# Softmax normalisation moved from the attention output to the probabilities, with matching changes to semaphores, scratch layout and engine roles

A Trainium2 kernel in raw Bass, reviewed for correctness before it was run.

## The reference

~~~python
import jax, jax.numpy as jnp
from jax import lax
import numpy as np
D_MODEL = 1024
BATCH = 1
SEQ = 256
DEPTH = 1
DEC_BATCH = 1
DEC_SEQ = 32
PAST_LEN = 256
CHUNK = 64
Q_BLOCK = 128
ATT_WIDTH = D_MODEL // 2
HEAD_DIM = 64
N_HEADS = ATT_WIDTH // HEAD_DIM
IDX_HEADS = 8
IDX_DIM = 64
TOPK_MAX = 256
POOL_WIDTH = D_MODEL - ATT_WIDTH
POOL_WINDOWS = (2, 4, 8, 16)
POOL_GROUPS = 4
POOL_GROUP_WIDTH = POOL_WIDTH // POOL_GROUPS
POOL_PAST = 15
N_EXPERTS = 32
TOP_K = 4
D_FF = D_MODEL
SWIGLU_LIMIT = 7.0
SWIGLU_ALPHA = 1.702
LN_EPS = 1e-5
DEEPNORM_ALPHA = (2 * DEPTH) ** 0.25
DEEPNORM_BETA = (8 * DEPTH) ** -0.25
Q_OFF = 0
K_OFF = Q_OFF + N_HEADS * HEAD_DIM
V_OFF = K_OFF + HEAD_DIM
QI_OFF = V_OFF + HEAD_DIM
KI_OFF = QI_OFF + IDX_HEADS * IDX_DIM
WI_OFF = KI_OFF + IDX_DIM
U_OFF = WI_OFF + IDX_HEADS
IN_COLS = U_OFF + POOL_WIDTH
kernel_name = "hymba_dsa_pool_moe_deepnorm_stream"
def _layer_norm(x, g, b):
    xf = x.astype(jnp.float32)
    mu = jnp.mean(xf, axis=-1, keepdims=True)
    xc = xf - mu
    var = jnp.mean(xc * xc, axis=-1, keepdims=True)
    y = xc * lax.rsqrt(var + LN_EPS)
    return (y * g.astype(jnp.float32) + b.astype(jnp.float32)).astype(x.dtype)
def _split_proj(h, w_in):
    B, T, _ = h.shape
    p = h @ w_in
    q = p[..., Q_OFF:K_OFF].reshape(B, T, N_HEADS, HEAD_DIM)
    k = p[..., K_OFF:V_OFF]
    v = p[..., V_OFF:QI_OFF]
    qi = p[..., QI_OFF:KI_OFF].reshape(B, T, IDX_HEADS, IDX_DIM)
    ki = p[..., KI_OFF:WI_OFF]
    wi = p[..., WI_OFF:U_OFF]
    u = p[..., U_OFF:IN_COLS]
    return q, k, v, qi, ki, wi, u
def _dsa_attend(q, wi, qi, q_pos, k_all, v_all, ki_all, k_pos, topk):
    idx_logits = jnp.einsum('bqhd,bld->bqhl', qi, ki_all).astype(jnp.float32) * (IDX_DIM ** -0.5)
    idx_w = wi.astype(jnp.float32) * (IDX_HEADS ** -0.5)
    score = jnp.einsum('bqh,bqhl->bql', idx_w, jax.nn.relu(idx_logits))
    visible = (k_pos[None, :] // CHUNK) <= (q_pos[:, None] // CHUNK)
    score = jnp.where(visible[None], score, -jnp.inf)
    _, sel = lax.top_k(score, topk)
    gather = jax.vmap(lambda rows, ids: rows[ids])
    k_sel = gather(k_all, sel)
    v_sel = gather(v_all, sel)
    sel_ok = (k_pos[sel] // CHUNK) <= (q_pos[None, :, None] // CHUNK)
    logits = jnp.einsum('bqhd,bqjd->bqhj', q, k_sel).astype(jnp.float32) * (HEAD_DIM ** -0.5)
    logits = jnp.where(sel_ok[:, :, None, :], logits, -jnp.inf)
    probs = jax.nn.softmax(logits, axis=-1).astype(v_sel.dtype)
    out = jnp.einsum('bqhj,bqjd->bqhd', probs, v_sel)
    return out.reshape(out.shape[0], out.shape[1], N_HEADS * HEAD_DIM)
def _dsa_prompt(q, wi, qi, k, v, ki, topk):
    B, S = q.shape[0], q.shape[1]
    nb = S // Q_BLOCK
    pos = jnp.arange(S, dtype=jnp.int32)
    def blocks(a):
        return jnp.moveaxis(a.reshape((B, nb, Q_BLOCK) + a.shape[2:]), 1, 0)
    def one_block(args):
        qb, wb, qib, pb = args
        return _dsa_attend(qb, wb, qib, pb, k, v, ki, pos, topk)
    out = lax.map(one_block, (blocks(q), blocks(wi), blocks(qi), pos.reshape(nb, Q_BLOCK)))
    return jnp.moveaxis(out, 0, 1).reshape(B, S, N_HEADS * HEAD_DIM)
def _pool_mix(u, prefix, pos, pool_w, pool_scale):
    B, T, C = u.shape
    P = prefix.shape[1]
    ext = jnp.concatenate([prefix, u], axis=1).astype(jnp.float32)
    cs = jnp.concatenate([jnp.zeros((B, 1, C), jnp.float32), jnp.cumsum(ext, axis=1)], axis=1)
    means = []
    for g, w in enumerate(POOL_WINDOWS):
        c0, c1 = g * POOL_GROUP_WIDTH, (g + 1) * POOL_GROUP_WIDTH
        wsum = cs[:, P + 1:P + 1 + T, c0:c1] - cs[:, P + 1 - w:P + 1 - w + T, c0:c1]
        count = jnp.minimum(w, pos + 1).astype(jnp.float32)
        means.append(wsum / count[None, :, None])
    diff = (jnp.concatenate(means, axis=-1) - u.astype(jnp.float32)).astype(u.dtype)
    diff = diff.reshape(B, T, POOL_GROUPS, POOL_GROUP_WIDTH)
    y = jnp.einsum('btgc,gcd->btgd', diff, pool_w).reshape(B, T, C)
    return y * pool_scale
def _moe(h, w_router, b_router, w1, b1, w2, b2):
    B, T, D = h.shape
    xt = h.reshape(B * T, D)
    logits = (xt @ w_router + b_router).astype(jnp.float32)
    top_val, top_idx = lax.top_k(logits, TOP_K)
    top_w = jax.nn.softmax(top_val, axis=-1)
    gates = jnp.einsum('nk,nke->ne', top_w, jax.nn.one_hot(top_idx, N_EXPERTS, dtype=jnp.float32)).astype(h.dtype)
    out = jnp.zeros_like(xt)
    for e in range(N_EXPERTS):
        gu = xt @ w1[e] + b1[e]
        gate = jnp.minimum(gu[:, :D_FF], SWIGLU_LIMIT)
        up = jnp.clip(gu[:, D_FF:], -SWIGLU_LIMIT, SWIGLU_LIMIT)
        act = (up + 1) * (gate * jax.nn.sigmoid(SWIGLU_ALPHA * gate))
        out = out + gates[:, e:e + 1] * (act @ w2[e] + b2[e])
    return out.reshape(B, T, D)
def _block_tail(h, att, pool, w_o, ln1_g, ln1_b, w_router, b_router, w1, b1, w2, b2, ln2_g, ln2_b):
    mix = jnp.concatenate([att, pool], axis=-1) @ w_o
    h1 = _layer_norm(DEEPNORM_ALPHA * h + mix, ln1_g, ln1_b)
    m = _moe(h1, w_router, b_router, w1, b1, w2, b2)
    return _layer_norm(DEEPNORM_ALPHA * h1 + m, ln2_g, ln2_b)
def setup_inputs(seed: int = 0) -> dict:
    key = jax.random.key(seed)
    ks = jax.random.split(key, 24)
    f32 = jnp.float32
    nrm = lambda k, shape: jax.random.normal(k, shape, f32)
    w_in = nrm(ks[7], (DEPTH, D_MODEL, IN_COLS)) * D_MODEL ** -0.5
    w_in = w_in.at[:, :, V_OFF:QI_OFF].multiply(DEEPNORM_BETA)
    return {
        'x_prompt': nrm(ks[0], (BATCH, SEQ, D_MODEL)),
        'x_sample': nrm(ks[1], (DEC_BATCH, DEC_SEQ, D_MODEL)),
        'cache_k': nrm(ks[2], (DEPTH, DEC_BATCH, PAST_LEN, HEAD_DIM)),
        'cache_v': nrm(ks[3], (DEPTH, DEC_BATCH, PAST_LEN, HEAD_DIM)),
        'cache_kidx': nrm(ks[4], (DEPTH, DEC_BATCH, PAST_LEN, IDX_DIM)),
        'state_pool': nrm(ks[5], (DEPTH, DEC_BATCH, POOL_PAST, POOL_WIDTH)),
        'ln0_g': 1.0 + 0.02 * nrm(ks[6], (D_MODEL,)),
        'ln0_b': 0.02 * nrm(ks[8], (D_MODEL,)),
        'w_in': w_in,
        'w_o': nrm(ks[9], (DEPTH, D_MODEL, D_MODEL)) * (D_MODEL ** -0.5) * DEEPNORM_BETA,
        'pool_w': nrm(ks[10], (DEPTH, POOL_GROUPS, POOL_GROUP_WIDTH, POOL_GROUP_WIDTH)) * POOL_GROUP_WIDTH ** -0.5,
        'pool_scale': 1.0 + 0.02 * nrm(ks[11], (DEPTH, POOL_WIDTH)),
        'ln1_g': 1.0 + 0.02 * nrm(ks[12], (DEPTH, D_MODEL)),
        'ln1_b': 0.02 * nrm(ks[13], (DEPTH, D_MODEL)),
        'w_router': nrm(ks[14], (DEPTH, D_MODEL, N_EXPERTS)) * D_MODEL ** -0.5,
        'b_router': 0.01 * nrm(ks[15], (DEPTH, N_EXPERTS)),
        'w1': nrm(ks[16], (DEPTH, N_EXPERTS, D_MODEL, 2 * D_FF)) * D_MODEL ** -0.5,
        'b1': 0.01 * nrm(ks[17], (DEPTH, N_EXPERTS, 2 * D_FF)),
        'w2': nrm(ks[18], (DEPTH, N_EXPERTS, D_FF, D_MODEL)) * (D_FF ** -0.5) * DEEPNORM_BETA,
        'b2': 0.01 * nrm(ks[19], (DEPTH, N_EXPERTS, D_MODEL)),
        'ln2_g': 1.0 + 0.02 * nrm(ks[20], (DEPTH, D_MODEL)),
        'ln2_b': 0.02 * nrm(ks[21], (DEPTH, D_MODEL)),
    }
def reference(x_prompt, x_sample, cache_k, cache_v, cache_kidx, state_pool, ln0_g, ln0_b, w_in, w_o,
              pool_w, pool_scale, ln1_g, ln1_b, w_router, b_router, w1, b1, w2, b2, ln2_g, ln2_b):
    hp = _layer_norm(x_prompt, ln0_g, ln0_b)
    hs = _layer_norm(x_sample, ln0_g, ln0_b)
    Bp, S = hp.shape[0], hp.shape[1]
    T = hs.shape[1]
    L_past = cache_k.shape[2]
    topk_p = min(TOPK_MAX, S // 4)
    topk_s = min(TOPK_MAX, (L_past + T) // 4)
    pos_p = jnp.arange(S, dtype=jnp.int32)
    pos_s = L_past + jnp.arange(T, dtype=jnp.int32)
    pos_all = jnp.arange(L_past + T, dtype=jnp.int32)
    kp_l, vp_l, kip_l, pp_l, ks_l, vs_l, kis_l, ps_l = [], [], [], [], [], [], [], []
    for l in range(DEPTH):
        tail = (w_o[l], ln1_g[l], ln1_b[l], w_router[l], b_router[l], w1[l], b1[l], w2[l], b2[l], ln2_g[l], ln2_b[l])
        qp, kp, vp, qip, kip, wip, up = _split_proj(hp, w_in[l])
        att_p = _dsa_prompt(qp, wip, qip, kp, vp, kip, topk_p)
        zero_prefix = jnp.zeros((Bp, POOL_PAST, POOL_WIDTH), up.dtype)
        pool_p = _pool_mix(up, zero_prefix, pos_p, pool_w[l], pool_scale[l])
        kp_l.append(kp)
        vp_l.append(vp)
        kip_l.append(kip)
        pp_l.append(jnp.concatenate([zero_prefix, up], axis=1)[:, -POOL_PAST:])
        hp = _block_tail(hp, att_p, pool_p, *tail)
        qs, kn, vn, qis, kin, wis, us = _split_proj(hs, w_in[l])
        k_all = jnp.concatenate([cache_k[l], kn], axis=1)
        v_all = jnp.concatenate([cache_v[l], vn], axis=1)
        ki_all = jnp.concatenate([cache_kidx[l], kin], axis=1)
        att_s = _dsa_attend(qs, wis, qis, pos_s, k_all, v_all, ki_all, pos_all, topk_s)
        pool_s = _pool_mix(us, state_pool[l], pos_s, pool_w[l], pool_scale[l])
        ks_l.append(kn)
        vs_l.append(vn)
        kis_l.append(kin)
        ps_l.append(jnp.concatenate([state_pool[l], us], axis=1)[:, -POOL_PAST:])
        hs = _block_tail(hs, att_s, pool_s, *tail)
    return (hp, hs, jnp.stack(kp_l), jnp.stack(vp_l), jnp.stack(kip_l), jnp.stack(pp_l),
            jnp.stack(ks_l), jnp.stack(vs_l), jnp.stack(kis_l), jnp.stack(ps_l))
_drawn_inputs = setup_inputs
def setup_inputs(seed=0):
    import zlib
    import numpy as np
    out = dict(_drawn_inputs(seed))
    spreads = {}
    factors = {'pool_scale': 3.45,
     'b_router': 3.426,
     'b1': 8.0,
     'b2': 8.0,
     'ln2_g': 2.946,
     'ln2_b': 2.749}
    for name, (base, spread) in spreads.items():
        noise = np.random.default_rng([zlib.crc32(name.encode()), seed]).standard_normal(out[name].shape)
        drawn = base * np.exp(spread * noise) if base else spread * noise
        out[name] = __import__('jax').numpy.asarray(drawn.astype(out[name].dtype))
    for name, factor in factors.items():
        out[name] = (out[name] * factor).astype(out[name].dtype)
    return out
~~~

## The kernel before

This version passed the check below.

Parts that the change does not touch are left out, as marked.

~~~python
from contextlib import ExitStack
import concourse.bass as bass
from concourse import mybir
F32 = mybir.dt.float32
F32R = mybir.dt.float32r
BF16 = mybir.dt.bfloat16
I32 = mybir.dt.int32
ALU = mybir.AluOpType
ACT = mybir.ActivationFunctionType
AX = mybir.AxisListType.X
P = 128
CHUNK = 64
HEAD_DIM = 64
N_HEADS = 8
POOL_PAST = 15
WINDOWS = (2, 4, 8, 16)
TOP_K = 4
LIMIT = 7.0
SWIGLU_ALPHA = 1.702
LN_EPS = 1e-5
RESIDUAL = 2.0 ** 0.25
HIDDEN_KEY = -1.0e30
TAKEN = -3.0e38
ROUND = 8388608.0
BLK = 64
def encoder_kernel(nc, ins, outs):
# ... lines 27 to 30 left out
    S, D = x_prompt.shape[1:]
    TS = x_sample.shape[1]
    PAST = cache_k.shape[2]
    NE = w_router.shape[2]
    F = w2.shape[2]
    IN = w_in.shape[2]
    KT = D // P
    TOK = S + TS
    NT = 3
    TOKP = NT * P
# ... lines 41 to 43 left out
    K_OFF = N_HEADS * HEAD_DIM
    QI_OFF = K_OFF + 2 * HEAD_DIM
    KI_OFF = QI_OFF + N_HEADS * HEAD_DIM
    U_OFF = KI_OFF + HEAD_DIM + N_HEADS
    KW = HEAD_DIM + N_HEADS
    LAST_BLK = -(-TOK // BLK)
    MAXM = TOK * TOP_K // BLK + 2
    MAXP = NE + MAXM
    SLOT = 2 * 2 * F
    NSLOT = 6
    WIDE_PAIR = 4
    UW = POOL_PAST + S + POOL_PAST + TS
    U_S = POOL_PAST + S
    with ExitStack() as ctx:
        def sb(name, shape, dt=F32):
            return ctx.enter_context(nc.sbuf_tensor(name, shape, dt))
        def sem(name):
            return ctx.enter_context(nc.semaphore(name))
# ... lines 62 to 103 left out
        BP = KT * D + NT * D
# ... lines 105 to 128 left out
        spare = ring[:, 2:6, :].rearrange("p s n -> p (s n)")
        qiT = carve(spare, 4 * TOK).rearrange("p (i t) -> p i t", i=4)
        kiT2 = carve(spare, S + PAST + TS)
        kvT = carve(spare, TOK)
        kwT = carve(spare, TOK)
        relu_sb = carve(spare, 4 * 288).rearrange("p (b h n) -> p b h n", b=2, h=2)
        cache_rows = carve(spare, 2 * P).rearrange("p (c d) -> p c d", c=2)
        assert used[0] <= SLOT
        used[0] = SLOT
        bias_f = carve(spare, 3 * F)[0:3 * NE, :]
        state_rows = carve(spare, 4 * P)[0:POOL_PAST, :]
        pool_w_sb = carve(spare, 4 * P).rearrange("p (g c) -> p g c", g=4)
        assert used[0] == 2 * SLOT
        qT = carve(spare, 4 * TOK).rearrange("p (i t) -> p i t", i=4)
        kT2 = carve(spare, S + PAST + TS)
        probsT = carve(spare, 2 * 8 * P)
        bias_round = probsT.bitcast(BF16)[0:2 * NE, 0:3 * F]
        head_of = carve(spare, N_HEADS * HEAD_DIM)[0:N_HEADS, :]
        cache_vr = carve(spare, 2 * HEAD_DIM).rearrange("p (c d) -> p c d", c=2)
        diffT = carve(spare, 4 * TOK).rearrange("p (g t) -> p g t", g=4)
        rcount = carve(spare, 4 * 16).rearrange("p (g n) -> p g n", g=4)
        probs = carve(spare, 8 * 288)
        invT = carve(spare, P)[0:N_HEADS, :]
        assert used[0] <= 4 * SLOT
        used[0] = 0
        xT = carve(area, KT * BLK).rearrange("p (k s) -> p k s", k=KT)
        pick = carve(area, NT * BLK).bitcast(BF16).rearrange("p (t h s) -> p t h s", t=NT, h=2)
        g_sb = carve(area, F // 2)
        u_sb = carve(area, F // 2)
# ... lines 158 to 167 left out
        ps = ctx.enter_context(nc.psum_tensor("ps", [P, 8, 512], F32))
# ... lines 169 to 225 left out
        qk_ps = sem("qk_ps")
        qk_used = sem("qk_used")
        max_ready = sem("max_ready")
        exp_done = sem("exp_done")
        probsT_ps = sem("probsT_ps")
        probsT_sb = sem("probsT_sb")
        inv_ready = sem("inv_ready")
        invT_ps = sem("invT_ps")
        invT_sb = sem("invT_sb")
        share_done = sem("share_done")
        share_sb = sem("share_sb")
        pv_ps = sem("pv_ps")
        att_ready = sem("att_ready")
        wo_ps = sem("wo_ps")
        h1T_ps = sem("h1T_ps")
        h1T_sb = sem("h1T_sb")
        router_ps = sem("router_ps")
# ... lines 243 to 320 left out
        def w1_part(e, s):
            return w1_v[e, s // 2, :, s % 2 * SLOT:(s % 2 + 1) * SLOT]
        def feature(k):
            return slice(k // 4 * 512 + k % 4, (k // 4 + 1) * 512, 4)
        def spot(k):
            return k % 4 * 2 + k // 4
        def quads(w, q):
            return w.rearrange("p (m c) -> p m c", c=4)[:, :, 2 * q:2 * q + 2]
        def proj_bank(i):
            return 4 + (i % 3 if i < 10 else i % 2)
        scored = [(t, pair) for pair in range(4) for t in range(2)] + [(2, pair) for pair in range(4)]
        def share_ps(t):
            return ps[:, 6, 0:4 * tiles[t][1]]
        def qk_bank(h):
            return ps[:, h % 3, :]
        block = ctx.enter_context(nc.Block())
        @block.sync
        def _(sp):
            for t in range(2):
# ... lines 340 to 374 left out
            for t in range(2):
                for off, dram in ((0, k_prompt), (HEAD_DIM, v_prompt), (P, kidx_prompt)):
                    sp.dma_start(dram[0, 0, t * P:(t + 1) * P, :],
                                 kv_rows[:, t, off:off + HEAD_DIM]).then_inc(rows_out, 16)
            for off, dram in ((0, k_sample), (HEAD_DIM, v_sample), (P, kidx_sample)):
                sp.dma_start(dram[0, 0], kv_rows[0:TS, 2, off:off + HEAD_DIM]).then_inc(rows_out, 16)
            sp.wait_ge(proj_ps, 10)
            sp.dma_start(w_o_sb, w_o[0].rearrange("(k p) n -> p k n", p=P)).then_inc(w_o_in, 16)
# ... lines 383 to 391 left out
            sp.dma_start(ring[:, 3, :], w1_part(0, 3)).then_inc(w_in_slot[3], 16)
            sp.wait_ge(pv_ps, NT)
            sp.wait_ge(att_ready, NT)
            sp.wait_ge(rows_out, 16 * 11)
            for h in range(2):
# ... lines 397 to 449 left out
        def _(pool):
            nc.gpsimd.memset(rows[:, 2, :], 0.0).then_inc(zero_rows, 1)
            nc.gpsimd.memset(ident[:, :], 0.0).then_inc(ident0, 1)
            pool.wait_ge(ident0, 1)
            nc.gpsimd.affine_select(out=ident[:, :], in_=ident[:, :], compare_op=ALU.not_equal, fill=1.0, base=0,
                                    pattern=[[-1, P]], channel_multiplier=1).then_inc(ident_ready, 1)
            nc.gpsimd.memset(before[:, :], 0.0).then_inc(before0, 1)
            pool.wait_ge(before0, 1)
            nc.gpsimd.affine_select(out=before[:, :], in_=before[:, :], compare_op=ALU.is_ge, fill=1.0, base=0,
                                    pattern=[[-1, P]], channel_multiplier=1).then_inc(const_ready, 1)
            nc.gpsimd.memset(ones_b[:, :], 1.0).then_inc(const_ready, 1)
            pool.wait_ge(ident_ready, 1)
            nc.gpsimd.tensor_copy(ident_b[:, :], ident[:, :]).then_inc(const_ready, 1)
            nc.gpsimd.memset(same_exp[:, NE:NE + 1], 0.0)
            nc.gpsimd.tensor_tensor(same_exp[:, 0:NE], ident[0:3 * NE, 0:NE], ident[0:3 * NE, NE:2 * NE],
                                    ALU.add).then_inc(same0, 1)
            pool.wait_ge(same0, 1)
            nc.gpsimd.tensor_tensor(same_exp[:, 0:NE], same_exp[:, 0:NE], ident[0:3 * NE, 2 * NE:3 * NE],
                                    ALU.add).then_inc(const_ready, 1)
            nc.gpsimd.memset(eps[:, :], LN_EPS)
            nc.gpsimd.memset(logits[:, :, :], 0.0).then_inc(const_ready, 1)
            nc.gpsimd.iota(iota_slot[:, :], [[1, (LAST_BLK + 1) * BLK]], base=0, channel_multiplier=0,
                           allow_small_or_imprecise_dtypes=True).then_inc(const_ready, 1)
            nc.gpsimd.iota(passes[:, 0:NE], [[1, NE]], base=0, channel_multiplier=0)
            nc.gpsimd.memset(passes[:, MAXP:MAXP + NE], 0)
            nc.gpsimd.iota(pass_no[:, :], [[0, 1]], base=0, channel_multiplier=1,
                           allow_small_or_imprecise_dtypes=True)
            nc.gpsimd.iota(rcount[:, :, :], [[0, 4], [1, 16]], base=1, channel_multiplier=0,
                           allow_small_or_imprecise_dtypes=True).then_inc(const_ready, 1)
            nc.gpsimd.memset(uext[:, :, 0:POOL_PAST], 0.0).then_inc(const_ready, 1)
            nc.gpsimd.tensor_copy(head_of.rearrange("q (h d) -> q h d", h=N_HEADS),
                                  ident[0:N_HEADS, 0:N_HEADS].unsqueeze(2)
                                  .broadcast_to([N_HEADS, N_HEADS, HEAD_DIM])).then_inc(const_ready, 1)
            pool.wait_ge(proj_sb, len(order))
            pool.wait_ge(stateT_sb, 1)
            pool.wait_ge(proj_ps, len(order))
            src, dst, step = uext, sums_a, 0
            for level in range(4):
                back = 1 << level
                a = 2 * back - 1
                nc.gpsimd.tensor_tensor(dst[:, level:4, a:UW], src[:, level:4, a:UW],
                                        src[:, level:4, a - back:UW - back], ALU.add).then_inc(pool_step, 1)
                step += 1
# ... lines 493 to 495 left out
            pool.wait_ge(proj_ps, len(order))
            nc.gpsimd.tensor_copy(bias_parts, bias_f).then_inc(bias_ready, 1)
            pool.wait_ge(ln_in[2], 32)
            with pool.Fori(WIDE_PAIR, last_wide(pool)) as i:
# ... lines 500 to 505 left out
            pool.wait_ge(scaled, 1)
            nc.gpsimd.tensor_tensor(out_acc[:, 0, :], out_acc[:, 0, :], ln2[:, 1, :], ALU.add).then_inc(result[0], 1)
        @block.tensor
        def _(pe):
            mm = nc.tensor.matmul
            tr = nc.tensor.transpose
            def rows_to_tokT(ready):
                for t, (t0, n, _) in enumerate(tiles):
# ... lines 514 to 522 left out
                    if t == 2:
                        last.then_inc(ready, 1)
            def keep_warm(n, bank=7):
                for _ in range(n):
                    mm(ps[:, bank, 0:P], ident[:, :], ident[:, :], start=True, stop=True)
# ... lines 528 to 595 left out
            def logits_of(t):
                t0, n, nk = tiles[t]
                k0 = 0 if t < 2 else S
                for h in range(N_HEADS):
                    done = N_HEADS * t + h
                    if h >= 3:
                        pe.wait_ge(qk_used, done - 2)
                    elif h == 0 and t >= 1:
                        pe.wait_ge(qk_used, done)
                    r = slice(h % 2 * HEAD_DIM, (h % 2 + 1) * HEAD_DIM)
                    mm(qk_bank(h)[0:n, 0:nk], qT[r, h // 2, t0:t0 + n], kT2[r, k0:k0 + nk],
                       start=True, stop=True).then_inc(qk_ps, 1)
            pe_groups = [0]
            def attend(t):
                t0, n, nk = tiles[t]
                nl = -(-nk // P)
                pe.wait_ge(exp_done, t + 1)
                if t >= 1:
                    pe.wait_ge(att_ready, t)
                for c in range(nl):
                    lw = min(P, nk - c * P)
                    for hg in range(2):
                        g = pe_groups[0]
                        if g >= 2:
                            pe.wait_ge(probsT_sb, g - 1)
                        for q in range(4):
                            h = 4 * hg + q
                            last = tr(ps[0:lw, 6 + g % 2, q * n:(q + 1) * n],
                                      probs[0:n, h * nk + c * P:h * nk + c * P + lw], ident[0:n, 0:n])
                        last.then_inc(probsT_ps, 1)
                        pe_groups[0] += 1
                keep_warm(3, bank=2)
                pe.wait_ge(probsT_sb, pe_groups[0])
                pe.wait_ge(inv_ready, t + 1)
                tr(ps[0:N_HEADS, 7, 0:n], row_inv[0:n, t, :], ident[0:n, 0:n]).then_inc(invT_ps, 1)
                if t == 0:
                    pe.wait_ge(const_ready, 9)
                pe.wait_ge(invT_sb, t + 1)
                for k in range(4):
                    last = mm(share_ps(t)[:, k * n:(k + 1) * n], head_of[:, k * P:(k + 1) * P], invT[:, 0:n],
                              start=True, stop=True)
                last.then_inc(share_done, 1)
                for c in range(nl):
                    lw = min(P, nk - c * P)
                    if t < 2:
                        v = kv_rows[0:lw, c, HEAD_DIM:P]
                    else:
                        v = cache_vr[0:lw, c, :] if c < 2 else kv_rows[0:lw, 2, HEAD_DIM:P]
                    pT = probsT[0:lw, c * N_HEADS * n:(c + 1) * N_HEADS * n].rearrange("p (k r n) -> p k r n", r=2, n=n)
                    for odd in range(2):
                        last = mm(ps[odd * HEAD_DIM:(odd + 1) * HEAD_DIM, 3, 0:4 * n].rearrange("p (k n) -> p k n", n=n),
                                  v, pT[:, :, odd, :], start=(c == 0), stop=(c == nl - 1))
                last.then_inc(pv_ps, 1)
            def mix(t, ks, start, stop):
                t0, n, _ = tiles[t]
                for k in ks:
                    for half in range(2):
# ... lines 653 to 681 left out
            pe.wait_ge(w_o_in, 16)
            pe.wait_ge(att_ready, 1)
            pe.wait_ge(qk_used, NT * N_HEADS)
            mix(0, att_ks, True, False)
            pe.wait_ge(small_in, 64)
# ... lines 687 to 696 left out
            mix(1, pool_ks, True, False)
            pe.wait_ge(att_ready, 2)
            mix(1, att_ks, False, True)
            def rows_to_ps(t, banks):
                _, n, _ = tiles[t]
                pe.wait_ge(ln_done, NT + t + 1)
                for j in range(KT):
                    dst = ps[:, banks[j // 4], (j % 4) * P:(j % 4) * P + n] if t < 2 \
                        else ps[:, banks[0], j * n:(j + 1) * n]
                    last = tr(dst, rows[0:n, t, j:D:KT], ident[0:n, 0:n])
                    if t < 2 and j % 4 == 3:
                        last.then_inc(h1T_ps, 1)
                if t == 2:
                    last.then_inc(h1T_ps, 1)
            def route(t, copies):
                t0, n, _ = tiles[t]
                pe.wait_ge(h1T_sb, copies)
                for j in range(KT):
                    last = mm(ps[0:n, t // 2, t * NE:(t + 1) * NE], tokT[:, j, t0:t0 + n], w_router_sb[:, j, :],
                              start=(j == 0), stop=(j == KT - 1))
                return last
            pe.wait_ge(share_sb, NT)
            rows_to_ps(0, (6, 7))
            mix(2, pool_ks, True, False)
            pe.wait_ge(att_ready, 3)
            mix(2, att_ks, False, True)
            route(0, 2)
            rows_to_ps(1, (4, 5))
            keep_warm(4)
            route(1, 4).then_inc(router_ps, 1)
            keep_warm(4)
            rows_to_ps(2, (3,))
            keep_warm(4)
            pe.wait_ge(const_ready, 9)
            pe.wait_ge(gates_ready, 1)
            for t in range(2):
                for u in range(t + 1):
                    last = mm(ps[:, 4, t * NE:(t + 1) * NE], ones_b[:, :] if u < t else before[:, :],
                              chosen_b[:, u, :], start=(u == 0), stop=(u == t))
            last.then_inc(prefix_ps, 1)
            route(2, 5).then_inc(router_ps, 1)
            keep_warm(3)
            pe.wait_ge(pick_first, 1)
            def gather_first(t, stop):
                for g in range(2):
                    last = mm(ps[g * BLK:(g + 1) * BLK, 2, :], pick0[:, t, 0, :], rows[:, t, g * 512:(g + 1) * 512],
                              start=(t == 0), stop=stop)
                return last
            gather_first(0, False)
            gather_first(1, False)
# ... lines 747 to 918 left out
        def _(act):
# ... lines 920 to 946 left out
            def take(i):
# ... lines 948 to 950 left out
                if i in (0, 5):
                    lo, raw = (kiT2, kwT) if i == 0 else (kT2, kvT)
                    for half in range(2):
                        r = slice(half * HEAD_DIM, (half + 1) * HEAD_DIM)
                        copy(lo[r, 0:S], bank[0:HEAD_DIM, 0:S])
                        copy(lo[r, S + PAST:S + PAST + TS], bank[0:HEAD_DIM, S:TOK])
                    copy(raw[0:w, :], bank[0:w, 0:TOK]).then_inc(proj_sb, 1)
                elif i < 5:
                    copy(qiT[:, i - 1, :], bank[:, 0:TOK]).then_inc(proj_sb, 1)
                elif i < 10:
                    copy(qT[:, i - 6, :], bank[:, 0:TOK]).then_inc(proj_sb, 1)
                else:
                    g = i - 10
                    copy(uext[:, g, POOL_PAST:U_S], bank[:, 0:S])
                    copy(uext[:, g, U_S + POOL_PAST:UW], bank[:, S:TOK]).then_inc(proj_sb, 1)
            def heads_rows():
                act.wait_ge(kvrow_ps, 1)
# ... lines 968 to 1007 left out
            def exp_of(t):
                _, n, nk = tiles[t]
                act.wait_ge(max_ready, t + 1)
                for h in range(N_HEADS):
                    p = probs[0:n, h * nk:(h + 1) * nk]
                    last = nc.scalar.activation(p, p, ACT.Exp, bias=neg_max[0:n, t, h:h + 1],
                                                accum_out=row_sum[0:n, t, h:h + 1])
                last.then_inc(exp_done, 1)
            def probsT_copies(t):
                _, n, nk = tiles[t]
                if t >= 1:
                    act.wait_ge(pv_ps, t)
                for c in range(-(-nk // P)):
                    lw = min(P, nk - c * P)
                    for hg in range(2):
                        act.wait_ge(probsT_ps, groups[0] + 1)
                        at = (c * N_HEADS + 4 * hg) * n
                        copy(probsT[0:lw, at:at + 4 * n], ps[0:lw, 6 + groups[0] % 2, 0:4 * n])\
                            .then_inc(probsT_sb, 1)
                        groups[0] += 1
            def invT_copy(t):
                n = tiles[t][1]
                act.wait_ge(invT_ps, t + 1)
                copy(invT[:, 0:n], ps[0:N_HEADS, 7, 0:n]).then_inc(invT_sb, 1)
                act.wait_ge(share_done, t + 1)
                copy(probs[:, 0:4 * n], share_ps(t)[:, 0:4 * n]).then_inc(share_sb, 1)
            exp_of(0)
            take(10)
            take(11)
            probsT_copies(0)
            invT_copy(0)
            exp_of(1)
            take(12)
            take(13)
            act.wait_ge(stateT_ps, 1)
            copy(uext[:, :, U_S:U_S + POOL_PAST],
                 ps[:, 4, 0:4 * POOL_PAST].rearrange("p (g n) -> p g n", g=4)).then_inc(stateT_sb, 1)
            probsT_copies(1)
            invT_copy(1)
            exp_of(2)
            act.wait_ge(lastu_ps, 1)
            copy(last_u[:, :, :], ps[0:POOL_PAST, 4:6, :]).then_inc(lastu_sb, 1)
            probsT_copies(2)
            invT_copy(2)
            sqrt_of(NT, (0,))
            h1T_banks = (6, 7, 4, 5, 3)
            tokT_copies(h1T_ps, h1T_sb, h1T_banks, (0, 1))
            sqrt_of(NT, (1,))
            tokT_copies(h1T_ps, h1T_sb, h1T_banks, (2, 3))
            sqrt_of(NT, (2,))
# ... lines 1058 to 1135 left out
        def _(dve):
# ... lines 1137 to 1142 left out
            def layer_norm(t, n, src, base):
# ... lines 1144 to 1146 left out
                link(v.bn_aggr(moments[0:n, t, :], stats[0:n, t, :, :]))
                v.tensor_scalar(veps[0:n, t:t + 1], moments[0:n, t, 1:2], LN_EPS, None, ALU.add).then_inc(var_ready, 1)
                link(v.scalar_tensor_tensor(src, src, moments[0:n, t, 0:1], lnb[0:n, 0, :], ALU.subtract, ALU.mult))
                dve.wait_ge(std_ready, base + t + 1)
# ... lines 1151 to 1153 left out
            def variance(t, n, src):
# ... lines 1155 to 1157 left out
                link(v.bn_aggr(moments[0:n, t, :], stats[0:n, t, :, :]))
                v.tensor_scalar(veps[0:n, t:t + 1], moments[0:n, t, 1:2], LN_EPS, None, ALU.add).then_inc(var_ready, 1)
            def factors(t, n, base):
                dve.wait_ge(std_ready, base + t + 1)
                link(v.reciprocal(rstd[0:n, t:t + 1], std[0:n, t:t + 1]))
                v.scalar_tensor_tensor(shift[0:n, t:t + 1], moments[0:n, t, 0:1], -1.0, rstd[0:n, t:t + 1],
                                       ALU.mult, ALU.mult).then_inc(norm_ready, 1)
# ... lines 1165 to 1170 left out
                dve.wait_ge(tokT_ps, i + 1)
                t, q = i // 2, i % 2
                for j in range(4 * q, 4 * q + 4):
                    ins = v.tensor_scalar(tokT[:, j, t * P:(t + 1) * P], ps[:, i, (j % 4) * P:(j % 4 + 1) * P],
                                          ln0T[:, 0, j:j + 1], ln0T[:, 1, j:j + 1], ALU.mult, ALU.add)
                ins.then_inc(tokT_sb_v, 1)
            dve.wait_ge(const_ready, 9)
            for g, w in enumerate(WINDOWS):
                ins = v.tensor_scalar(rcount[:, g, :], rcount[:, g, :], float(w), None, ALU.min)
            link(ins)
            link(v.reciprocal(rcount[:, :, :], rcount[:, :, :]))
            dve.wait_ge(bias_in, 6 * 16)
            for part in (1, 2):
# ... lines 1184 to 1190 left out
            for t, (_, n, _) in enumerate(tiles):
                ins = v.tensor_scalar(w_idx[0:n, t, :], kv_rows[0:n, t, P + HEAD_DIM:P + KW],
                                      N_HEADS ** -0.5 * HEAD_DIM ** -0.5, None, ALU.mult)
            link(ins)
            def index_scores(i):
# ... lines 1196 to 1208 left out
            def hide_late_keys(t):
                _, n, nk = tiles[t]
                link(v.memset(score[0:CHUNK, t, nk - CHUNK:nk], HIDDEN_KEY))
            def scale_rows(t):
                n = tiles[t][1]
                dve.wait_ge(ln_in[0], 32)
                dve.wait_ge(normed, NT)
                dve.wait_ge(tokT_ps, 5)
                link(v.tensor_tensor(rows[0:n, t, :], rows[0:n, t, :], lnb[0:n, 0, :], ALU.mult))
                v.tensor_tensor(rows[0:n, t, :], rows[0:n, t, :], lnb[0:n, 1, :], ALU.add).then_inc(ln_done, 1)
            def keep_top(t):
                _, n, nk = tiles[t]
                sc = score[0:n, t, 0:nk]
                assert topk[t] % 8 == 0
                for _ in range(topk[t] // 8):
                    link(v.max(max8[0:n, t, :], sc))
                    link(v.match_replace(sc, max8[0:n, t, :], sc, TAKEN))
                link(v.tensor_scalar(sc, sc, TAKEN / 2, HIDDEN_KEY, ALU.is_gt, ALU.mult))
            def mask_logits(t):
                _, n, nk = tiles[t]
                if t >= 1:
                    dve.wait_ge(probsT_ps, [2, 6][t - 1])
                    dve.wait_ge(att_ready, t)
                for h in range(N_HEADS):
                    dve.wait_ge(qk_ps, N_HEADS * t + h + 1)
                    v.tensor_tensor_reduce(
                        out=probs[0:n, h * nk:(h + 1) * nk], in0=qk_bank(h)[0:n, 0:nk],
                        in1=score[0:n, t, 0:nk], scale=HEAD_DIM ** -0.5, scalar=TAKEN, op0=ALU.add, op1=ALU.max,
                        accum_out=row_max[0:n, t, h:h + 1]).then_inc(qk_used, 1)
                dve.wait_ge(qk_used, N_HEADS * (t + 1))
                v.tensor_scalar(neg_max[0:n, t, :], row_max[0:n, t, :], -1.0, None, ALU.mult).then_inc(max_ready, 1)
            def inverse(t):
                _, n, _ = tiles[t]
                dve.wait_ge(exp_done, t + 1)
                v.reciprocal(row_inv[0:n, t, :], row_sum[0:n, t, :]).then_inc(inv_ready, 1)
            def normalise(t):
                t0, n, _ = tiles[t]
                dve.wait_ge(pv_ps, t + 1)
                dve.wait_ge(share_sb, t + 1)
                v.tensor_tensor(attT[:, :, t0:t0 + n], ps[:, 3, 0:4 * n].rearrange("p (k n) -> p k n", n=n),
                                probs[:, 0:4 * n].rearrange("p (k n) -> p k n", n=n),
                                ALU.mult).then_inc(att_ready, 1)
            for pair in range(4):
                index_scores(2 * pair)
                index_scores(2 * pair + 1)
                if pair < NT:
                    scale_rows(pair)
            for t in range(2):
                hide_late_keys(t)
                keep_top(t)
            for i in range(8, 12):
                index_scores(i)
            mask_logits(0)
            keep_top(2)
            inverse(0)
            normalise(0)
            mask_logits(1)
            inverse(1)
            normalise(1)
            mask_logits(2)
            inverse(2)
            dve.wait_ge(pool_step, 4)
            dve.wait_ge(small_in, 64)
            for g, w in enumerate(WINDOWS):
                s = sums_a if g % 2 == 0 else sums_b
                link(v.tensor_tensor(s[:, g, POOL_PAST:POOL_PAST + 16], s[:, g, POOL_PAST:POOL_PAST + 16],
                                     rcount[:, g, :], ALU.mult))
                v.tensor_tensor(diffT[:, g, 0:16], s[:, g, POOL_PAST:POOL_PAST + 16],
                                uext[:, g, POOL_PAST:POOL_PAST + 16], ALU.subtract)
                v.scalar_tensor_tensor(diffT[:, g, 16:S], s[:, g, POOL_PAST + 16:U_S], 1.0 / w,
                                       uext[:, g, POOL_PAST + 16:U_S], ALU.mult, ALU.subtract)
                ins = v.scalar_tensor_tensor(diffT[:, g, S:TOK], s[:, g, U_S + POOL_PAST:UW], 1.0 / w,
                                             uext[:, g, U_S + POOL_PAST:UW], ALU.mult, ALU.subtract)
            ins.then_inc(pool_diff, 1)
            for g in range(4):
                dve.wait_ge(poolmm_ps, g + 1)
                v.tensor_scalar(tokT[:, 4 + g, :], ps[:, 4 + g % 2, 0:TOK], pool_scale_sb[:, g:g + 1], None,
                                ALU.mult).then_inc(poolT_sb, 1)
            def ln1(t):
                _, n, _ = tiles[t]
                dve.wait_ge(wo_ps, t + 1)
# ... lines 1290 to 1297 left out
                                                     ALU.mult, ALU.add)
                        link(ins)
                layer_norm(t, n, rows[0:n, t, :], NT)
            dve.wait_ge(ln_done, NT)
            dve.wait_ge(ln_in[1], 32)
            ln1(0)
            normalise(2)
            ln1(1)
            ln1(2)
            dve.wait_ge(rows_out, 16 * 11)
            v.memset(chosen[:, 2, :], 0.0)
            v.memset(chosen_b[:, 2, :], 0.0)
            ins = v.memset(gate_w[:, :, NE:NE + 1], 0.0)
            link(ins)
            link(v.memset(place[:, :, NE:NE + 1], -1.0))
            def choose(ts, n):
# ... lines 1314 to 1316 left out
                link(v.tensor_tensor(logits[0:n, tl, :], at,
                                     b_router_sb[0:n, :].unsqueeze(1).broadcast_to([n, len(ts), NE]), ALU.add))
                for t in ts:
                    ins = v.max(top8[:, t, :], logits[:, t, :])
                link(ins)
                v.tensor_tensor(shifted[:, tl, :], logits[:, tl, :],
                                top8[:, tl, 0:1].broadcast_to([P, len(ts), NE]), ALU.subtract).then_inc(top_ready, 1)
                link(v.memset(top8[:, tl, TOP_K:8], -TAKEN))
                for t in ts:
# ... lines 1326 to 1339 left out
            def select(e):
                v.tensor_copy(sel[:, :], same_exp[:, e].broadcast_to([3 * NE, BLK])).then_inc(sel_ready, 1)
            choose((0, 1), P)
            dve.wait_ge(gates_ready, 1)
# ... lines 1344 to 1352 left out
            count = ps[:, 5, NE:2 * NE]
            link(v.tensor_scalar(n_more, count, float(BLK), None, ALU.is_gt))
            for b in range(2, LAST_BLK):
                link(v.scalar_tensor_tensor(n_more, count, float(b * BLK), n_more, ALU.is_gt, ALU.add))
            link(v.tensor_tensor_scan(incl, n_more, n_more, 0.0, ALU.add, ALU.bypass))
            half = earlier_of[0:1, 0:1]
            link(v.tensor_scalar(half, incl[0:1, NE - 1:NE], 0.5, 0.25, ALU.mult, ALU.add))
            link(v.tensor_scalar(half, half, ROUND, None, ALU.add))
            dve.wait_ge(const_ready, 9)
            link(v.tensor_scalar(passes[:, 2 * MAXP:2 * MAXP + 1], half, float(NE // 2 - 2) - ROUND, None, ALU.add))
            begun = earlier_of[:, 0:NE - 1]
            v.tensor_scalar(begun, incl[:, 0:NE - 1], pass_no[:, :], None, ALU.is_le).then_inc(count_ready, 1)
            dve.wait_ge(count_ready, 1)
            v.tensor_reduce(pass_cols[:, 0:1], begun, AX, ALU.add)
            link(v.tensor_tensor(n_more[:, 0:NE - 1], n_more[:, 0:NE - 1], begun, ALU.mult))
            link(v.tensor_reduce(pass_cols[:, 1:2], n_more[:, 0:NE - 1], AX, ALU.add))
            link(v.tensor_scalar(pass_cols[:, 1:2], pass_cols[:, 1:2], pass_no[:, :], -float(BLK), ALU.subtract, ALU.mult))
            v.tensor_scalar(pass_cols[:, 1:2], pass_cols[:, 1:2], float(BLK), None, ALU.add).then_inc(pass_cols_ready, 1)
            dve.wait_ge(top_exp, 1)
            link(v.tensor_tensor(weighed[:, :, :], expo[:, :, :], chosen[:, :, :], ALU.mult))
            link(v.tensor_reduce(top_s[:, :], weighed[:, :, :], AX, ALU.add))
            link(v.tensor_scalar(top_s[:, :], top_s[:, :], 1.0, None, ALU.max))
            link(v.reciprocal(top_r[:, :], top_s[:, :]))
            v.tensor_tensor(gate_w[:, :, 0:NE], weighed[:, :, :],
                            top_r[:, :].unsqueeze(2).broadcast_to([P, NT, NE]), ALU.mult).then_inc(gates_ready, 1)
            dve.wait_ge(gates_ready, 3)
            link(v.tensor_copy(pick, pick0))
# ... lines 1380 to 1383 left out
            for t, (_, n, _) in enumerate(tiles):
                v.tensor_scalar(out_acc[0:n, t, :], rows[0:n, t, :], RESIDUAL, None, ALU.mult).then_inc(acc_init, 1)
            dve.wait_ge(acc_init, NT)
            v.tensor_scalar(giveT[:, :], out_acc[:, 0, 0:TOKP], 0.0, None, ALU.mult).then_inc(giveT_ready, 1)
            v.tensor_scalar(y_sb[:, :], out_acc[:, 0, :], 0.0, None, ALU.mult).then_inc(y_ready, 1)
            dve.wait_ge(x_gathered, 1)
            for t in range(NT):
# ... lines 1391 to 1403 left out
            def swiglu(gu, gate, sig, up, prod, want, h_out):
                dve.wait_ge(gu, want)
                v.tensor_scalar(g_sb, ps_gu[:, 0, :], LIMIT, None, ALU.min).then_inc(gate, 1)
                v.tensor_scalar(u_sb, ps_gu[:, 1, :], LIMIT, -LIMIT, ALU.min, ALU.max).then_inc(up, 1)
                dve.wait_ge(gate, want)
# ... lines 1409 to 1413 left out
            def swiglu_half(q, e):
                g_q, u_q = quads(g_sb, q), quads(u_sb, q)
                dve.wait_ge(slot_free[3], e + 1)
                v.tensor_scalar(g_q, quads(ps_gu[:, 0, :], q), LIMIT, None, ALU.min).then_inc(half_gate, 1)
                v.tensor_scalar(u_q, quads(ps_gu[:, 1, :], q), LIMIT, -LIMIT, ALU.min, ALU.max).then_inc(half_up, 1)
                dve.wait_ge(half_gate, q + 1)
# ... lines 1420 to 1430 left out
            def expert(e, last=False):
# ... lines 1432 to 1436 left out
                if last:
# ... lines 1438 to 1442 left out
                    dve.wait_ge(last_give, 1)
                    v.tensor_scalar(last_y[BLK:P, :], ps_y[BLK:P, :], gcol[BLK:P, :], None, ALU.mult).then_inc(y_dve, 1)
                    return
                swiglu(slot_free[3], gate_ready, sig_ready, up_ready, prod_ready, e + 1, h_ready)
# ... lines 1447 to 1458 left out
            def statistics(t):
# ... lines 1460 to 1464 left out
                link(v.bn_aggr(moments[0:n, t, :], stats[0:n, t, :, :]))
                v.tensor_scalar(veps[0:n, t:t + 1], moments[0:n, t, 1:2], LN_EPS, None, ALU.add).then_inc(var_ready, 1)
            def centre(t):
                n = tiles[t][1]
                v.scalar_tensor_tensor(halves(out_acc[0:n, t, :]), ps_sum[t][0:n], moments[0:n, t, 0:1],
                                       halves(ln2[0:n, 0, :]), ALU.subtract, ALU.mult).then_inc(centred, 1)
                dve.wait_ge(std_ready, 2 * NT + t + 1)
                v.reciprocal(rstd[0:n, t:t + 1], std[0:n, t:t + 1]).then_inc(norm_ready, 1)
            statistics(0)
            centre(0)
# ... lines 1475 to 1484 left out
_INS = ['x_prompt', 'x_sample', 'cache_k', 'cache_v', 'cache_kidx', 'state_pool', 'ln0_g', 'ln0_b', 'w_in', 'w_o',
        'pool_w', 'pool_scale', 'ln1_g', 'ln1_b', 'w_router', 'b_router', 'w1', 'b1', 'w2', 'b2', 'ln2_g', 'ln2_b']
_OUTS = [(1, 256, 1024), (1, 32, 1024), (1, 1, 256, 64), (1, 1, 256, 64), (1, 1, 256, 64), (1, 1, 15, 512),
         (1, 1, 32, 64), (1, 1, 32, 64), (1, 1, 32, 64), (1, 1, 15, 512)]
def kernel(**inputs):
# ... lines 1490 to 1495 left out
    for name in _INS:
        a = _np.ascontiguousarray(inputs[name])
        arrays[f"in_{name}_dram"] = a
        ins.append(nc.dram_tensor(f"in_{name}_dram", a.shape, _mybir.dt.from_np(a.dtype), kind="ExternalInput").ap())
    for i, shape in enumerate(_OUTS):
        outs.append(nc.dram_tensor(f"out_{i}_dram", shape, _mybir.dt.float32, kind="ExternalOutput").ap())
# ... lines 1502 to 1505 left out
~~~

## The change

The kernel used to normalise after the PV product. It transposed the reciprocal row sums, spread them over the head dimensions with a matmul and multiplied the PV result on VectorE. The new version has VectorE scale each half of the heads by `row_inv` as soon as ScalarE has exponentiated that half. TensorE then transposes scaled probabilities, and ScalarE copies the finished PV bank into `attT`. This removes `head_of`, `invT`, five semaphores and a round trip between PE and ACT, and it hides tile 0's scaling between the rounds of `keep_top(2)`.

~~~diff
--- before.py
+++ after.py
@@ -142,14 +142,12 @@
         qT = carve(spare, 4 * TOK).rearrange("p (i t) -> p i t", i=4)
         kT2 = carve(spare, S + PAST + TS)
         probsT = carve(spare, 2 * 8 * P)
         bias_round = probsT.bitcast(BF16)[0:2 * NE, 0:3 * F]
-        head_of = carve(spare, N_HEADS * HEAD_DIM)[0:N_HEADS, :]
         cache_vr = carve(spare, 2 * HEAD_DIM).rearrange("p (c d) -> p c d", c=2)
         diffT = carve(spare, 4 * TOK).rearrange("p (g t) -> p g t", g=4)
         rcount = carve(spare, 4 * 16).rearrange("p (g n) -> p g n", g=4)
         probs = carve(spare, 8 * 288)
-        invT = carve(spare, P)[0:N_HEADS, :]
         assert used[0] <= 4 * SLOT
         used[0] = 0
         xT = carve(area, KT * BLK).rearrange("p (k s) -> p k s", k=KT)
         pick = carve(area, NT * BLK).bitcast(BF16).rearrange("p (t h s) -> p t h s", t=NT, h=2)
@@ -228,13 +226,9 @@
         max_ready = sem("max_ready")
         exp_done = sem("exp_done")
         probsT_ps = sem("probsT_ps")
         probsT_sb = sem("probsT_sb")
-        inv_ready = sem("inv_ready")
-        invT_ps = sem("invT_ps")
-        invT_sb = sem("invT_sb")
-        share_done = sem("share_done")
-        share_sb = sem("share_sb")
+        scaled_probs = sem("scaled_probs")
         pv_ps = sem("pv_ps")
         att_ready = sem("att_ready")
         wo_ps = sem("wo_ps")
         h1T_ps = sem("h1T_ps")
@@ -328,10 +322,8 @@
             return w.rearrange("p (m c) -> p m c", c=4)[:, :, 2 * q:2 * q + 2]
         def proj_bank(i):
             return 4 + (i % 3 if i < 10 else i % 2)
         scored = [(t, pair) for pair in range(4) for t in range(2)] + [(2, pair) for pair in range(4)]
-        def share_ps(t):
-            return ps[:, 6, 0:4 * tiles[t][1]]
         def qk_bank(h):
             return ps[:, h % 3, :]
         block = ctx.enter_context(nc.Block())
         @block.sync
@@ -476,11 +468,8 @@
                            allow_small_or_imprecise_dtypes=True)
             nc.gpsimd.iota(rcount[:, :, :], [[0, 4], [1, 16]], base=1, channel_multiplier=0,
                            allow_small_or_imprecise_dtypes=True).then_inc(const_ready, 1)
             nc.gpsimd.memset(uext[:, :, 0:POOL_PAST], 0.0).then_inc(const_ready, 1)
-            nc.gpsimd.tensor_copy(head_of.rearrange("q (h d) -> q h d", h=N_HEADS),
-                                  ident[0:N_HEADS, 0:N_HEADS].unsqueeze(2)
-                                  .broadcast_to([N_HEADS, N_HEADS, HEAD_DIM])).then_inc(const_ready, 1)
             pool.wait_ge(proj_sb, len(order))
             pool.wait_ge(stateT_sb, 1)
             pool.wait_ge(proj_ps, len(order))
             src, dst, step = uext, sums_a, 0
@@ -608,14 +597,14 @@
             pe_groups = [0]
             def attend(t):
                 t0, n, nk = tiles[t]
                 nl = -(-nk // P)
-                pe.wait_ge(exp_done, t + 1)
                 if t >= 1:
                     pe.wait_ge(att_ready, t)
                 for c in range(nl):
                     lw = min(P, nk - c * P)
                     for hg in range(2):
+                        pe.wait_ge(scaled_probs, 2 * t + hg + 1)
                         g = pe_groups[0]
                         if g >= 2:
                             pe.wait_ge(probsT_sb, g - 1)
                         for q in range(4):
@@ -623,19 +612,10 @@
                             last = tr(ps[0:lw, 6 + g % 2, q * n:(q + 1) * n],
                                       probs[0:n, h * nk + c * P:h * nk + c * P + lw], ident[0:n, 0:n])
                         last.then_inc(probsT_ps, 1)
                         pe_groups[0] += 1
-                keep_warm(3, bank=2)
+                keep_warm(2, bank=2)
                 pe.wait_ge(probsT_sb, pe_groups[0])
-                pe.wait_ge(inv_ready, t + 1)
-                tr(ps[0:N_HEADS, 7, 0:n], row_inv[0:n, t, :], ident[0:n, 0:n]).then_inc(invT_ps, 1)
-                if t == 0:
-                    pe.wait_ge(const_ready, 9)
-                pe.wait_ge(invT_sb, t + 1)
-                for k in range(4):
-                    last = mm(share_ps(t)[:, k * n:(k + 1) * n], head_of[:, k * P:(k + 1) * P], invT[:, 0:n],
-                              start=True, stop=True)
-                last.then_inc(share_done, 1)
                 for c in range(nl):
                     lw = min(P, nk - c * P)
                     if t < 2:
                         v = kv_rows[0:lw, c, HEAD_DIM:P]
@@ -714,9 +694,8 @@
                 for j in range(KT):
                     last = mm(ps[0:n, t // 2, t * NE:(t + 1) * NE], tokT[:, j, t0:t0 + n], w_router_sb[:, j, :],
                               start=(j == 0), stop=(j == KT - 1))
                 return last
-            pe.wait_ge(share_sb, NT)
             rows_to_ps(0, (6, 7))
             mix(2, pool_ks, True, False)
             pe.wait_ge(att_ready, 3)
             mix(2, att_ks, False, True)
@@ -726,9 +705,9 @@
             route(1, 4).then_inc(router_ps, 1)
             keep_warm(4)
             rows_to_ps(2, (3,))
             keep_warm(4)
-            pe.wait_ge(const_ready, 9)
+            pe.wait_ge(const_ready, 8)
             pe.wait_ge(gates_ready, 1)
             for t in range(2):
                 for u in range(t + 1):
                     last = mm(ps[:, 4, t * NE:(t + 1) * NE], ones_b[:, :] if u < t else before[:, :],
@@ -1011,9 +990,10 @@
                 for h in range(N_HEADS):
                     p = probs[0:n, h * nk:(h + 1) * nk]
                     last = nc.scalar.activation(p, p, ACT.Exp, bias=neg_max[0:n, t, h:h + 1],
                                                 accum_out=row_sum[0:n, t, h:h + 1])
-                last.then_inc(exp_done, 1)
+                    if h % 4 == 3:
+                        last.then_inc(exp_done, 1)
             def probsT_copies(t):
                 _, n, nk = tiles[t]
                 if t >= 1:
                     act.wait_ge(pv_ps, t)
@@ -1024,32 +1004,31 @@
                         at = (c * N_HEADS + 4 * hg) * n
                         copy(probsT[0:lw, at:at + 4 * n], ps[0:lw, 6 + groups[0] % 2, 0:4 * n])\
                             .then_inc(probsT_sb, 1)
                         groups[0] += 1
-            def invT_copy(t):
-                n = tiles[t][1]
-                act.wait_ge(invT_ps, t + 1)
-                copy(invT[:, 0:n], ps[0:N_HEADS, 7, 0:n]).then_inc(invT_sb, 1)
-                act.wait_ge(share_done, t + 1)
-                copy(probs[:, 0:4 * n], share_ps(t)[:, 0:4 * n]).then_inc(share_sb, 1)
+            def attended(t):
+                t0, n, _ = tiles[t]
+                act.wait_ge(pv_ps, t + 1)
+                copy(attT[:, :, t0:t0 + n],
+                     ps[:, 3, 0:4 * n].rearrange("p (k n) -> p k n", n=n)).then_inc(att_ready, 1)
             exp_of(0)
             take(10)
             take(11)
             probsT_copies(0)
-            invT_copy(0)
+            attended(0)
             exp_of(1)
             take(12)
             take(13)
             act.wait_ge(stateT_ps, 1)
             copy(uext[:, :, U_S:U_S + POOL_PAST],
                  ps[:, 4, 0:4 * POOL_PAST].rearrange("p (g n) -> p g n", g=4)).then_inc(stateT_sb, 1)
             probsT_copies(1)
-            invT_copy(1)
+            attended(1)
             exp_of(2)
             act.wait_ge(lastu_ps, 1)
             copy(last_u[:, :, :], ps[0:POOL_PAST, 4:6, :]).then_inc(lastu_sb, 1)
             probsT_copies(2)
-            invT_copy(2)
+            attended(2)
             sqrt_of(NT, (0,))
             h1T_banks = (6, 7, 4, 5, 3)
             tokT_copies(h1T_ps, h1T_sb, h1T_banks, (0, 1))
             sqrt_of(NT, (1,))
@@ -1173,9 +1152,9 @@
                 for j in range(4 * q, 4 * q + 4):
                     ins = v.tensor_scalar(tokT[:, j, t * P:(t + 1) * P], ps[:, i, (j % 4) * P:(j % 4 + 1) * P],
                                           ln0T[:, 0, j:j + 1], ln0T[:, 1, j:j + 1], ALU.mult, ALU.add)
                 ins.then_inc(tokT_sb_v, 1)
-            dve.wait_ge(const_ready, 9)
+            dve.wait_ge(const_ready, 8)
             for g, w in enumerate(WINDOWS):
                 ins = v.tensor_scalar(rcount[:, g, :], rcount[:, g, :], float(w), None, ALU.min)
             link(ins)
             link(v.reciprocal(rcount[:, :, :], rcount[:, :, :]))
@@ -1215,40 +1194,39 @@
                 dve.wait_ge(normed, NT)
                 dve.wait_ge(tokT_ps, 5)
                 link(v.tensor_tensor(rows[0:n, t, :], rows[0:n, t, :], lnb[0:n, 0, :], ALU.mult))
                 v.tensor_tensor(rows[0:n, t, :], rows[0:n, t, :], lnb[0:n, 1, :], ALU.add).then_inc(ln_done, 1)
-            def keep_top(t):
+            def keep_top(t, between=()):
                 _, n, nk = tiles[t]
                 sc = score[0:n, t, 0:nk]
                 assert topk[t] % 8 == 0
-                for _ in range(topk[t] // 8):
+                for r in range(topk[t] // 8):
                     link(v.max(max8[0:n, t, :], sc))
                     link(v.match_replace(sc, max8[0:n, t, :], sc, TAKEN))
+                    if r in between:
+                        scale_probs(0, between.index(r))
                 link(v.tensor_scalar(sc, sc, TAKEN / 2, HIDDEN_KEY, ALU.is_gt, ALU.mult))
             def mask_logits(t):
                 _, n, nk = tiles[t]
                 if t >= 1:
                     dve.wait_ge(probsT_ps, [2, 6][t - 1])
-                    dve.wait_ge(att_ready, t)
                 for h in range(N_HEADS):
                     dve.wait_ge(qk_ps, N_HEADS * t + h + 1)
                     v.tensor_tensor_reduce(
                         out=probs[0:n, h * nk:(h + 1) * nk], in0=qk_bank(h)[0:n, 0:nk],
                         in1=score[0:n, t, 0:nk], scale=HEAD_DIM ** -0.5, scalar=TAKEN, op0=ALU.add, op1=ALU.max,
                         accum_out=row_max[0:n, t, h:h + 1]).then_inc(qk_used, 1)
                 dve.wait_ge(qk_used, N_HEADS * (t + 1))
                 v.tensor_scalar(neg_max[0:n, t, :], row_max[0:n, t, :], -1.0, None, ALU.mult).then_inc(max_ready, 1)
-            def inverse(t):
-                _, n, _ = tiles[t]
-                dve.wait_ge(exp_done, t + 1)
-                v.reciprocal(row_inv[0:n, t, :], row_sum[0:n, t, :]).then_inc(inv_ready, 1)
-            def normalise(t):
-                t0, n, _ = tiles[t]
-                dve.wait_ge(pv_ps, t + 1)
-                dve.wait_ge(share_sb, t + 1)
-                v.tensor_tensor(attT[:, :, t0:t0 + n], ps[:, 3, 0:4 * n].rearrange("p (k n) -> p k n", n=n),
-                                probs[:, 0:4 * n].rearrange("p (k n) -> p k n", n=n),
-                                ALU.mult).then_inc(att_ready, 1)
+            def scale_probs(t, hg):
+                _, n, nk = tiles[t]
+                hs = range(4 * hg, 4 * hg + 4)
+                dve.wait_ge(exp_done, 2 * t + hg + 1)
+                link(v.reciprocal(row_inv[0:n, t, 4 * hg:4 * hg + 4], row_sum[0:n, t, 4 * hg:4 * hg + 4]))
+                for h in hs:
+                    p = probs[0:n, h * nk:(h + 1) * nk]
+                    last = v.tensor_scalar(p, p, row_inv[0:n, t, h:h + 1], None, ALU.mult)
+                last.then_inc(scaled_probs, 1)
             for pair in range(4):
                 index_scores(2 * pair)
                 index_scores(2 * pair + 1)
                 if pair < NT:
@@ -1258,16 +1236,13 @@
                 keep_top(t)
             for i in range(8, 12):
                 index_scores(i)
             mask_logits(0)
-            keep_top(2)
-            inverse(0)
-            normalise(0)
+            keep_top(2, between=(2, 4))
             mask_logits(1)
-            inverse(1)
-            normalise(1)
+            for hg in range(2):
+                scale_probs(1, hg)
             mask_logits(2)
-            inverse(2)
             dve.wait_ge(pool_step, 4)
             dve.wait_ge(small_in, 64)
             for g, w in enumerate(WINDOWS):
                 s = sums_a if g % 2 == 0 else sums_b
@@ -1279,8 +1254,10 @@
                                        uext[:, g, POOL_PAST + 16:U_S], ALU.mult, ALU.subtract)
                 ins = v.scalar_tensor_tensor(diffT[:, g, S:TOK], s[:, g, U_S + POOL_PAST:UW], 1.0 / w,
                                              uext[:, g, U_S + POOL_PAST:UW], ALU.mult, ALU.subtract)
             ins.then_inc(pool_diff, 1)
+            for hg in range(2):
+                scale_probs(2, hg)
             for g in range(4):
                 dve.wait_ge(poolmm_ps, g + 1)
                 v.tensor_scalar(tokT[:, 4 + g, :], ps[:, 4 + g % 2, 0:TOK], pool_scale_sb[:, g:g + 1], None,
                                 ALU.mult).then_inc(poolT_sb, 1)
@@ -1300,9 +1277,8 @@
                 layer_norm(t, n, rows[0:n, t, :], NT)
             dve.wait_ge(ln_done, NT)
             dve.wait_ge(ln_in[1], 32)
             ln1(0)
-            normalise(2)
             ln1(1)
             ln1(2)
             dve.wait_ge(rows_out, 16 * 11)
             v.memset(chosen[:, 2, :], 0.0)
@@ -1357,9 +1333,9 @@
             link(v.tensor_tensor_scan(incl, n_more, n_more, 0.0, ALU.add, ALU.bypass))
             half = earlier_of[0:1, 0:1]
             link(v.tensor_scalar(half, incl[0:1, NE - 1:NE], 0.5, 0.25, ALU.mult, ALU.add))
             link(v.tensor_scalar(half, half, ROUND, None, ALU.add))
-            dve.wait_ge(const_ready, 9)
+            dve.wait_ge(const_ready, 8)
             link(v.tensor_scalar(passes[:, 2 * MAXP:2 * MAXP + 1], half, float(NE // 2 - 2) - ROUND, None, ALU.add))
             begun = earlier_of[:, 0:NE - 1]
             v.tensor_scalar(begun, incl[:, 0:NE - 1], pass_no[:, :], None, ALU.is_le).then_inc(count_ready, 1)
             dve.wait_ge(count_ready, 1)
~~~

## The check

The check is the build for the chip, then a run in the instruction-level simulator with its race detector on. The run must end, and the outputs must be finite and agree with the reference within bounds. The ways it can end:

A. it passes
B. a data race: two accesses to the same memory (SBUF, PSUM or DRAM) that nothing orders, a PSUM bank conflict among them
C. a semaphore race: a wait that different increments can meet, or an increment or clear that is not ordered with a wait and can change what the wait sees
D. deadlock or hang: instructions wait on each other for ever, whether the build finds the cycle, the simulator stops, or the run times out
E. NaN or inf turns up in an output or on the way
F. wrong values: finite, but they differ from the reference by more than the check allows
G. a read of memory that was never written or still holds another tile's data, or an access out of bounds
H. the build refuses the kernel: no space, an operand or instruction that the hardware rules do not allow, or a check of the builder such as low-precision accumulation
I. the chip stops the program with an error

## The review, before the run

**Counts.** `exp_done` now rises at h=3 and h=7, so tile t owns values 2t+1 and 2t+2. `scale_probs` waits for `2 * t + hg + 1` and raises `scaled_probs` once. `attend` waits for the same numbers, and its repeats for c>0 are already met. Each semaphore has one incrementing engine, and `att_ready` comes only from ACT. `const_ready` loses the `head_of` increment, leaving eight: before, ones_b, ident_b, same_exp, logits, iota_slot, rcount, uext. Every visible wait for 9 is now 8 or gone.

**probs.** DVE writes the logits, ACT exponentiates in place, DVE scales in place, PE reads.
- While ACT works on heads 4..7, DVE touches only heads 0..3 of `probs` and `row_sum`, so the bytes are disjoint.
- The reciprocal is under `link`, so the scalar operand is ready for the multiplies.
- `mask_logits` loses its `att_ready` wait but keeps `probsT_ps >= [2, 6][t - 1]`. With 128, 256 and 288 keys the transpose groups are 2, 4 and 6, so 2 and 6 mean every read of the previous tile has ended.
- The old share values no longer sit in `probs`, so nothing else needs that wait.

**PSUM.**
- Bank 3: `attended` waits `pv_ps`, and the next `attend` waits `att_ready` before overwriting. `rows_to_ps(2, (3,))` follows `att_ready, 3`.
- Banks 6/7: dropping the `share_sb` wait is sound, because `attend` waits for all `probsT_sb` before PV and nothing reads these banks afterwards until `rows_to_ps(0, (6, 7))`.
- Bank 2: `keep_warm(2, bank=2)` follows both `scaled_probs` waits, which imply that all eight logits of the tile were consumed. `logits_of(t+1)` must come after `attend(t)`. With the old `att_ready` wait in `mask_logits`, the opposite order would have deadlocked the passing version.

**Deadlock.**
- Tile 0: scaling inside `keep_top(2)` waits only for ACT's `exp_of(0)`, which needs only `mask_logits(0)`. The nine rounds include r=2 and r=4.
- Tile 1: `exp_of(1)` follows `attended(0)`, which needs PV(0), and PE reaches that with no later help from DVE.
- Tile 2: scaling now sits behind `pool_step` and `small_in`. Pool needs the projections and `stateT_sb`, all finished on ACT before `exp_of(2)`. The pool matmuls may wait for DVE to pass `scale_probs(2, ...)`, but that waits only for ACT.

**Least trusted: the ring refill.** `att_ready` 3 used to come from `normalise(2)`, after the DVE pool loop and `ln1(0)`, so it implied that the pool matmuls had finished reading `diffT`. It now comes early, from ACT. SP waits on it before the `for h in range(2)` that appears to refill the last two slots.

The layout also moved. Relative to slot 4, `cache_vr` is now 3744–3872, `diffT` 3872–5024, `rcount` to 5088 and `probs` to 7392 of 8192. `diffT` therefore straddles both slots.

- `diffT`: `pool_w_sb` ends exactly at the end of slot 3, and the same matmuls read it. SP's DMA into `ring[:, 3, :]` comes earlier in program order, so it must already be held until those matmuls are done. That guard covers the later refill too.
- `cache_vr`, `qT`, `kT2`, `probsT` and `probs` are covered by `pv_ps, NT`.
- `rcount` is covered because DVE's last use precedes `scale_probs(2)`, hence PV(2).

**attT.** The writer moves to ACT with the same `pv_ps` wait, and PE reads after `att_ready`. DVE no longer waits for PV(2) itself, but `ln1(2)` waits `wo_ps` 3, which follows it.

**Shapes and numerics.** The [n,1] scalar form is used elsewhere, and the 3-D PSUM copy matches the existing `stateT` copy. Scaling per head before a linear product is algebraically the same, and row sums are at least about 1. All 4n columns of bank 3 are written. Head order 2k+odd is unchanged.

The remaining risk is in omitted lines: an unseen wait on a changed count, or a refill that leaned on the old meaning of `att_ready`.

A 0.86, B 0.06, C 0.01, D 0.03, E 0.01, F 0.01, G 0.01, H 0.01, I 0.00

Forecast: A.

## The result

The version passed the check. It also gave the right result on a Trainium2 chip.

## Why

No earlier failing try or run with a part left out is shown. The argument below rests on the printed code, the earlier version's pass, and this version's pass and correct chip result.

**Half-tile handshake.** `exp_of` raises `exp_done` at h=3 and h=7. `scale_probs` waits for `exp_done >= 2 * t + hg + 1` and raises `scaled_probs` once. `attend` waits for `scaled_probs >= 2 * t + hg + 1`, so the three tiles use the values 1 to 6 on both semaphores. Had the second half waited only for `2 * t + 1`, DVE could have read `row_sum` for heads 4..7 before ACT finished them (not run).

**In-place use of `probs`.** ACT may still be exponentiating heads 4..7 while DVE scales heads 0..3, but the column ranges are disjoint. Before it writes the next tile, `mask_logits` waits for `probsT_ps` at `[2, 6][t - 1]`. Tiles 0 and 1 make 2 and 4 transpose groups, so these totals mean that every read of the previous tile is over. The removed `att_ready` wait there had protected the share values that ACT used to copy into `probs`, and that copy is gone.

**Scaling inside `keep_top(2, between=(2, 4))`.** `topk_s` is 288 // 4 = 72, which gives nine rounds, so r=2 and r=4 both occur. A position past round 8 would have skipped an increment, and PE in `attend(0)` would have waited for ever (not run).

**Bank 3.** ACT now reads it in `attended(t)` after `pv_ps >= t + 1`. PE's next `attend` waits for `att_ready >= t` before its transposes, and so before it rewrites the bank. `rows_to_ps(2, (3,))` comes after `pe.wait_ge(att_ready, 3)` in PE order.

**Banks 6 and 7.** The wait `pe.wait_ge(share_sb, NT)` before `rows_to_ps(0, (6, 7))` is gone. In the earlier version that wait needed `attend(2)` to stand earlier on PE, since `share_sb` 3 depended on it. `attend(2)` ends its transposes with `pe.wait_ge(probsT_sb, pe_groups[0])`, so ACT's reads of both banks are finished.

**Constants.** Removing `head_of` leaves eight increments of `const_ready`. The printed waits for 9 became 8 or disappeared; one left at 9 would have hung its engine (not run).

**Ring refill.** This is the riskiest place. With `head_of` gone, `diffT` moves from columns 4384–5536 to 3872–5024 past the start of ring slot 4, so it now straddles slots 4 and 5. `att_ready` 3 used to come from `normalise(2)`, after DVE's pool loop. It now comes from ACT, so DVE's order no longer makes it imply that the pool matmuls have finished. Whether PE's order still does depends on where `attend(2)` stands among them, which is not printed.

The likely guard is older. `pool_w_sb` fills the last 512 columns of ring slot 3, and the pool mix reads it together with `diffT`. SP's `sp.dma_start(ring[:, 3, :], w1_part(0, 3))` precedes the waits for `pv_ps` and `att_ready`, and in the passing version it must have been held until `pool_w_sb` was free. SP issues in order, so the later refill comes after that too.

**Numerics.** Scaling each row of a head by its own reciprocal sum before a linear product equals scaling the product afterwards, up to rounding.

**Not settled.** The wait that holds SP's slot 3 load, the body of the `for h in range(2)` loop, the pool matmuls, the place of `attend(2)` on PE and the definition of `link` are not printed. The pass means that the race detector found nothing unordered; it does not show which of those lines does it.

## On a chip

The Trainium skill's page "VectorE: DVE Perf Modes" reports that, on trn2, a fresh [P,1] value used as the next VectorE instruction's scalar operand is read stale when nothing waits in between. `row_inv` is such a value. Its reciprocal is issued under `link`, which seems to supply the wait, but the definition of `link` is not printed. Nothing shown says how closely the simulator reproduces that hazard, so the correct chip run is the direct evidence here.

## The review in hindsight

The forecast was right. The deciding step was under "Least trusted: the ring refill". It saw that `att_ready` 3 had lost the DVE order that made it mean "the pool matmuls are done" just as `diffT` moved across a slot boundary. It then looked for another order and named a likely one: "`pool_w_sb` ends exactly at the end of slot 3, and the same matmuls read it."

The column numbers check out: 1152 + 544 + 2048 puts `cache_vr` at 3744 and `diffT` at 3872, against a slot of 4096. The inference needs the earlier version's pass as its premise. The review says the DMA "must already be held" without naming that premise, though its closing line keeps the risk open.

The argument on PE order, that the old `att_ready` wait "would have deadlocked the passing version" had `logits_of(t+1)` preceded `attend(t)`, is a sound way to fix an order that the omitted lines hide.

## What to carry to other kernels

When a semaphore's increment moves to another engine or to an earlier point, list every waiter and ask what else the old increment implied. Here `att_ready` 3 also stood for the end of the pool matmuls. When a scratch tensor is removed, recompute the offsets of all that follow it, because a neighbour can cross into a region that a different wait protects. A version that passed is itself evidence: an order which would have deadlocked there cannot be the order in the lines it shares with the new one, and one which would have raced there is unlikely as far as the race detector would have caught it.
